# A change to a kernel

A Trainium2 kernel in raw Bass. Each change is traced through the code before it is run; then its result is given, and at the end why.

## The inputs

From the reference program:

~~~python
D_MODEL = 1024
BATCH = 1
SEQ = 256
DEPTH = 1
GRID_W = 64
CTX_LEN = 256
CHUNK = 128
RET_HEADS = 4
RET_DK = 128
RET_DV = 128
ML_HEADS = 4
ML_DH = 128
RET_W = RET_HEADS * RET_DK
RET_VW = RET_HEADS * RET_DV
ML_W = ML_HEADS * ML_DH
N_ML_GATES = 4 * ML_HEADS
FFN_HIDDEN = -((-8 * D_MODEL) // (3 * 256)) * 256
ROPE_BASE = 10000.0
EPS = 1e-6
IN_WIDTHS = (RET_W, RET_W, RET_VW, RET_VW, ML_W, ML_W, ML_W, ML_W, N_ML_GATES, D_MODEL, D_MODEL)
IN_COLS = sum(IN_WIDTHS)
DEPTH_2 = 2
NORM_EPS = 1e-6
NEG_INF = -1e30
A_HEADS = 8
A_KV_HEADS = 2
A_HEAD_DIM = 64
WINDOW = 128
A_BLOCK = 128
B_WIDTH = 512
B_GROUPS = 4
B_CHUNK = 128
C_HEADS = 8
C_Q_LORA = 384
C_KV_LORA = 256
C_NOPE = 64
C_ROPE = 32
C_V = 64
C_BLOCK = 128
D_WIDTH = 512
D_CONV = 3
N_EXPERTS = 16
EXPERT_FF = 1024
EC_FACTOR = 2
A_Q_W = A_HEADS * A_HEAD_DIM
A_KV_W = A_KV_HEADS * A_HEAD_DIM
EVEN_CTX_COLS = 2 * A_KV_W
EVEN_IN = EVEN_CTX_COLS + A_Q_W + 2 * B_WIDTH
EVEN_OUT = A_Q_W + B_WIDTH
def setup_inputs(seed=0):
    out = dict(first_inputs(seed))
    for name, value in second_inputs(seed + 1).items():
        if name != "x":
            out[name + "_2"] = value
    return out
def setup_inputs(seed=0):
    import zlib
    import numpy as np
    out = dict(_drawn_inputs(seed))
    spreads = {}
    factors = {'norm1_gain': 4.389,
     'norm2_gain': 7.098,
     'mod_b_2': 3.621,
     'norm2_g_2': 3.657,
     'ev_sink_2': 8.0,
     'ev_sgu_norm_g_2': 5.561,
     'ev_sgu_b_2': 2.891,
     'od_q_norm_g_2': 8.0,
     'od_w_uq_2': 2.916,
     'od_kv_norm_g_2': 8.0}
    for name, (base, spread) in spreads.items():
        noise = np.random.default_rng([zlib.crc32(name.encode()), seed]).standard_normal(out[name].shape)
        drawn = base * np.exp(spread * noise) if base else spread * noise
        out[name] = jnp.asarray(drawn.astype(out[name].dtype))
    for name, factor in factors.items():
        out[name] = (out[name] * factor).astype(out[name].dtype)
    return out
~~~

## The kernel

This version passes the check below. Parts that the changes do not touch are left out, as marked.

~~~python
from contextlib import ExitStack
import concourse.bass as bass
import numpy as np
from concourse import mybir
F32 = mybir.dt.float32
ACT = mybir.ActivationFunctionType
ALU = mybir.AluOpType
AX = mybir.AxisListType.X
P = 128
D = 1024
KD = D // P
N = 256
TC = N // P
HEADS = 4
# ... lines 15 to 17 left out
EARLY, SLOTS = 6, 7
# ... lines 19 to 25 left out
HD_SCALE = float(P) ** -0.5
# ... lines 27 to 100 left out
def weight_blocks(w):
# ... lines 102 to 106 left out
    ada, m_w, w_in = w["w_ada"][0], w["mod_w_2"], w["w_in"][0]
# ... lines 108 to 114 stand in the diff
            rows(m, ada if m[0] == "a" else m_w[1], int(m[1:]))
# ... lines 116 to 166 left out
    last = out[1, E - 1, 5].reshape(P, 4, 4, FF // 4)
# ... lines 168 to 171 left out
    for at, name in ((V_BADA, "b_ada"), (V_BM, "mod_b_2"), (V_N1, "norm1_gain"), (V_N2, "norm2_gain"),
                     (V_FG, "final_gain"), (V_C, "c"), (V_CC, "c_ctx"), (V_M1, "norm1_g_2"), (V_M2, "norm2_g_2"),
                     (V_FG2, "final_g_2"), (V_C2, "c_2"), (V_CC2, "c_ctx_2"), (V_EVB, "ev_sgu_b_2"),
                     (V_KV, "od_kv_norm_g_2"), (V_QN, "od_q_norm_g_2"), (V_CONV, "od_conv_w_2")):
# ... lines 176 to 211 left out
    def new(self, job, late=False):
        assert job not in self.place, job
        if late:
            b, self.next_late = self.next_late, 4 + (self.next_late - 3) % 4
        else:
            b, self.next_bank = self.next_bank, (self.next_bank + 1) % 8
        self.turns[b] += 1
        self.place[job] = (b, self.turns[b])
        return self.turns[b]
    def at(self, job):
        return self.place[job]
    def bank(self, job):
        return self.banks[:, self.at(job)[0], :]
    def is_free(self, job):
        b, turn = self.at(job)
        return self.drained[b], turn - 1
    def fills(self, job):
        return self.filled[self.at(job)[0]], 1
    def is_filled(self, job):
        b, turn = self.at(job)
        return self.filled[b], turn
    def is_drained(self, job):
        b, turn = self.at(job)
        return self.drained[b], turn
class Lane:
    def __init__(self, jobs, own, flag):
        self.jobs, self.own, self.flag = jobs, own, flag
        self.n, self.raised, self.last = 0, {}, None
    def steps(self):
        self.n += 1
        self.last = (self.own, self.n)
        return self.own, 1
    def raises(self, name):
        self.raised[name] = self.raised.get(name, 0) + 1
        self.last = (self.flag(name), self.raised[name])
        return self.flag(name), 1
    def frees(self, job):
        self.last = self.jobs.is_drained(job)
        return self.last[0], 1
def two_blocks(nc, t, widths, out):
    with ExitStack() as ctx:
# ... lines 253 to 255 left out
        def flag(name):
            if name not in semaphores:
                semaphores[name] = ctx.enter_context(nc.semaphore(name))
            return semaphores[name]
        ring = ctx.enter_context(nc.sbuf_tensor("ring", [P, SLOTS, 4096], F32))
        arena = sb("arena", 16384)
        xT = ctx.enter_context(nc.sbuf_tensor("xT", [P, KD, N], F32))
        cT = ctx.enter_context(nc.sbuf_tensor("cT", [P, KD, N], F32))
        hT = ctx.enter_context(nc.sbuf_tensor("hT", [P, 2, KD, N], F32))
# ... lines 265 to 277 left out
        def carve(at, *shape):
            n = int(np.prod(shape))
            assert at + n <= 16384, (at, shape)
            v = arena[:, at:at + n]
            if len(shape) == 1:
                return v
            names = "abcd"[:len(shape)]
            return v.rearrange(f"p ({' '.join(names)}) -> p {' '.join(names)}",
                               **dict(zip(names[1:], shape[1:])))
# ... lines 287 to 291 left out
        hlat, hctx = hT[:, 0], hT[:, 1]
# ... lines 293 to 311 left out
        vc_r = carve(4096, TC, 512)
        vc_m = carve(5120, TC, HEADS, P + 1)
# ... lines 314 to 316 left out
        rkT, mkT = carve(6160, HEADS, N), carve(7184, HEADS, N)
        rv, mv = carve(8208, TC, 512), carve(9232, TC, HEADS, P + 1)
# ... lines 319 to 342 left out
        e_cat = carve(9216, KD, 512)
        e_pT = [carve(13312 + 1024 * i, 2, 4, P) for i in range(2)]
        e_bias = hctx.rearrange("p k n -> p (k n)")[:, 512:1024].rearrange("p (g n) -> p g n", g=4)
        act_sum = [carve(9216 + 1024 * i, 4, N) for i in range(4)]
        weight_sum = [carve(13312 + 1024 * i, 4, N) for i in range(2)]
# ... lines 348 to 377 left out
        def late_work(l, e):
# ... lines 379 to 387 left out
            sums = [("cb", s, g, n) for g, n in at if at[g, n] == e for s in streams]
# ... lines 389 to 402 left out
        mk = carve(14816, N)
# ... lines 404 to 409 left out
        blocks, at = [], 0
# ... lines 411 to 414 left out
        index = {name: i for i, (name, _, _) in enumerate(blocks)}
        place, before, landed = {}, {}, {}
# ... lines 417 to 421 left out
        for name, _, _ in blocks:
# ... lines 423 to 440 left out
        jobs = Jobs(banks, filled, drained)
# ... lines 442 to 451 left out
        def arrives(name):
            return arrived[place[name]], landed[name]
# ... lines 454 to 459 left out
        def expert_rows(name):
# ... lines 461 to 471 left out
            base = carve(4096, 4096) if s == SLOTS else ring[:, s, :]
            return [base[:, FF * k:FF * k + FF] for k in range(4)]
# ... lines 474 to 477 left out
        def flat(a):
            names = "abcd"[:len(a.shape) - 1]
            return a.rearrange(f"p {' '.join(names)} -> p ({' '.join(names)})") if len(names) > 1 else a
        def columns(a, n):
            return a.unsqueeze(2).broadcast_to((a.shape[0], a.shape[1], n))
        def over(a, n):
# ... lines 484 to 504 stand in the diff
        ODD_TILES = [(0, j, c) for j in range(4) for c in range(TC)]
# ... lines 506 to 509 left out
        def _(eng):
            mm = nc.tensor.matmul
            def used(name, job):
                last_job[name] = job
            def filler(o, n):
                for _ in range(n):
# ... lines 516 to 549 left out
            def mods(l, b):
# ... lines 551 to 567 left out
            def sum_squares(tag, s):
# ... lines 569 to 571 left out
                for k in range(KD):
# ... lines 573 to 575 left out
                    ins = mm(o[:, 0:N], ones, hT[:, s, k, :], start=(k == 0), stop=(k == KD - 1))
                ins.then_inc(*jobs.fills(f"{tag}_ss{s}"))
            sum_squares.n = 0
            def scaled(name, k):
                eng.wait_ge(flag(name if k % 2 == 0 else f"{name}_v"), k // 2 + 1)
            def project(pieces, first=()):
                for j, (dst, terms) in enumerate(pieces):
                    for i, (a, b) in enumerate(terms):
                        if j == 0:
                            for name in first:
# ... lines 586 to 591 stand in the diff
            eng.wait_ge(flag("silu_c"), 1)
# ... lines 593 to 595 left out
            for b in range(4):
                mods("a", b)
# ... lines 598 to 600 left out
            def first_gates():
                eng.wait_ge(flag("gate_weights_in"), 16)
                for s in (1, 0):
                    eng.wait_ge(flag(f"h1_{s}"), 4)
                    eng.wait_ge(flag(f"h1_{s}_v"), 4)
                    if jobs.new(f"gate_parts{s}") > 1:
                        eng.wait_ge(*jobs.is_free(f"gate_parts{s}"))
                    o = jobs.bank(f"gate_parts{s}")
                    for r in range(2):
                        for g in range(4):
                            k = 2 * g + r
                            ins = mm(o[32 * g:32 * g + 32, 0:N], mg_w[:, k, :], hT[:, s, k, :],
                                     start=(r == 0), stop=(r == 1), skip_group_check=True)
                    ins.then_inc(*jobs.fills(f"gate_parts{s}"))
                for s in (1, 0):
                    eng.wait_ge(*jobs.is_drained(f"gate_parts{s}"))
                    if jobs.new(f"gates{s}") > 1:
# ... lines 618 to 624 stand in the diff
                    job = f"c_{n}{c}"
# ... lines 626 to 636 stand in the diff
                    turn("src_cols", [(64 * c, carve(G0 + 768 + 256 * 6, 256)[0:64, P * c:P * c + P]) for c in range(TC)]).then_inc(*jobs.fills("src_cols"))
# ... lines 638 to 645 left out
                    mm(o[:, 0:64], mc[0:64, :].broadcast_to((64, P)), ident[0:64, 0:64], start=True, stop=True).then_inc(*jobs.fills("mc_rep"))
                for c in range(TC):
                    job = f"x_{n}{c}"
# ... lines 649 to 662 stand in the diff
                if jobs.new(job) > 1:
                    eng.wait_ge(*jobs.is_free(job))
                o = jobs.bank(job)
# ... lines 666 to 672 stand in the diff
                    job = f"s_ml{d}{a}"
# ... lines 674 to 676 left out
                    project([(o[:, 129 * j:129 * j + 129],
                                      [(k_src[1][d][:, c, P * h:P * h + P], vc_m[:, c, h, :])
                                       for c in range(TC)]) for j, h in enumerate((2 * a, 2 * a + 1))]).then_inc(*jobs.fills(job))
            for n in ("rq", "mq", "rg", "mo"):
                eng.wait_ge(*arrives(n))
# ... lines 682 to 806 left out
            for b in range(KF // 2):
                eng.wait_ge(*arrives(f"fi{b}"))
                w = slot(f"fi{b}", 512)
                for a in range(2):
# ... lines 811 to 816 left out
                    project([(o[:, N * m:N * m + N],
                                      [(w[:, k, 256 * m + P * a:256 * m + P * a + P], hlat[:, k, :])
                                       for k in range(KD)]) for m in range(2)],
                            first=["h2_0"] if b + a == 0 else []).then_inc(*jobs.fills(job))
                used(f"fi{b}", job)
            eng.wait_ge(*jobs.is_drained(f"fi{KF - 1}"))
            for b in range(KD):
# ... lines 824 to 829 left out
                project([(o[:, 0:N], [(w[:, k, :], f_g[:, k, :]) for k in range(KF)])]).then_inc(*jobs.fills(job))
                used(f"fo{b}", job)
# ... lines 832 to 834 left out
            def even_kv(s):
                w = slot("ekv", 256)
                k_ins = project([(jobs.bank("e_k")[:, N * s:N * s + N], [(w[:, k, 0:P], hT[:, s, k, :]) for k in range(KD)])],
                                first=[f"h3_{s}"])
                o = jobs.bank("e_v")
                v_ins = project([(o[:, P * (2 * s + c):P * (2 * s + c) + P],
# ... lines 841 to 888 stand in the diff
            eng.wait_ge(*arrives("ekv"))
            even_kv(1)
            def conv_inputs(n, a):
                eng.wait_ge(*arrives(n))
# ... lines 893 to 897 left out
                project([(o[:, N * j:N * j + N],
                          [(w[:, k, P * (2 * a + j):P * (2 * a + j) + P], hlat[:, k, :])
# ... lines 900 to 1293 left out
            for s in (1, 0):
                for j in range(2):
                    ins = project([(jobs.bank(f"ock{j}")[:, N * s:N * s + N],
                                    [(w[:, k, P * j:P * j + P], hT[:, s, k, :]) for k in range(KD)])],
                                  first=[f"h5_{s}"] if j == 0 else [])
# ... lines 1299 to 1415 left out
        def _(eng):
            def load(name):
                _, cols, src = blocks[index[name]]
# ... lines 1419 to 1518 left out
        def _(eng):
# ... lines 1520 to 1542 left out
            def scale_shift(tag, s, L, c, which, hname):
                for a in range(4):
                    eng.wait_ge(flag(f"{tag}_divided{s}"), a + 1)
                    A(hT[:, s, 2 * a, :], hT[:, s, 2 * a, :], ACT.Identity, scale=gainA[:, s, 2 * a:2 * a + 1],
                      bias=shift_of(L, which, c, 2 * a)).then_inc(*act.raises(hname))
# ... lines 1548 to 1559 left out
                mod_copy("a", b)
# ... lines 1561 to 1566 stand in the diff
                eng.wait_ge(*act.last)
                A(dst, x, ACT.Abs).then_inc(*act.steps())
                eng.wait_ge(*act.last)
                A(dst, dst, ACT.Exp, scale=-1.0).then_inc(*act.steps())
                eng.wait_ge(*act.last)
                A(dst, dst, ACT.Ln, bias=ones[0:dst.shape[0], 0:1]).then_inc(*act.raises(flagged))
# ... lines 1573 to 1576 left out
            for i, s in enumerate((1, 0)):
                eng.wait_ge(flag("forget_rows"), i + 1)
                log_sigmoid_part(rL[0:64, :], rF[0:64, :], "log1p")
                eng.wait_ge(flag("stabilised"), i + 1)
# ... lines 1581 to 1614 stand in the diff
                A(decay[:, h, 0:N], phase[:, R_TS:R_TS + N], ACT.Exp, scale=lg[:, h:h + 1]).then_inc(*act.steps())
                ins = A(decay[:, h, N:2 * N], phase[:, R_ST:R_ST + N], ACT.Exp, scale=lg[:, 4 + h:5 + h])
                if h < HEADS - 1:
                    ins.then_inc(*act.steps())
            ins.then_inc(*act.raises("decays"))
            for n, dst in (("rq", rqT), ("mq", mqT)):
                for c in range(TC):
# ... lines 1622 to 1626 left out
                    A(flat(dst[:, 2 * c:2 * c + 2, :]), o[:, :], ACT.Copy).then_inc(*act.frees(f"x_{n}{c}"))
# ... lines 1628 to 1635 left out
            def ret_decays(h):
# ... lines 1637 to 1640 left out
                for d in range(2):
                    eng.wait_ge(*act.last)
                    A(q_ret[:, h % 2, d, :], phase[:, (R_T1, R_TR)[d]:(R_T1, R_TR)[d] + N], ACT.Exp,
                               scale=lg[:, 4 * d + h:4 * d + h + 1]).then_inc(*act.raises("ret_decay"))
# ... lines 1645 to 1717 left out
            def attention(tag, tiles, p, pT, scale, with_sink):
                T = len(tiles)
                for i in range(T + 2):
# ... lines 1721 to 1733 left out
                    if i < T:
# ... lines 1735 to 1740 left out
                        for y in range(2):
                            job = f"{tag}_s{i}{y}"
                            eng.wait_ge(*jobs.is_filled(job))
                            A(p[:, i % 2, y, 0:w], jobs.bank(job)[:, 0:w], ACT.Exp, bias=a[:, 2 + y:3 + y], scale=scale,
                              accum_out=a[:, 4 + y:5 + y]).then_inc(*act.frees(job))
                    if tag == "oa" and i in CONV_AT:
# ... lines 1747 to 1749 left out
                        A(flat(o_hh[:, 2 * a:2 * a + 2, :]), o[:, :], ACT.Copy).then_inc(*act.frees(f"{n}{a}"))
# ... lines 1751 to 1767 stand in the diff
            A(e_k, o[:, :], ACT.Copy).then_inc(*act.frees("e_k"))
            parts_copied("eq", 1)
            seven_last("eq", ACT.Copy)
            eng.wait_ge(*jobs.is_drained("eq_c"))
            eng.wait_ge(*act.last)
            for i in range(4):
                r, x = 32 * i, 32 * (i ^ 1)
                ins = A(e_swapped[r:r + 32, 0, :], e_k[x:x + 32, 0:N], ACT.Copy)
# ... lines 1776 to 1786 left out
            seven_last("ew", ACT.Copy)
            parts_copied("eu", 0, 1)
# ... lines 1789 to 1791 left out
            parts_copied("eu", 1)
            eng.wait_ge(flag("sgu_var"), 1)
            eng.wait_ge(*act.last)
            A(lnst[:, :, 2], lnst[:, :, 2], ACT.Sqrt, scale=1.0 / 512, bias=eps).then_inc(*act.raises("sgu_std"))
# ... lines 1796 to 1802 stand in the diff
            seven_last("eu", ACT.Gelu_apprx_tanh)
            attention("ea", EVEN_TILES, e_p, e_pT, 64.0 ** -0.5, True)
            def routed(l, streams, residuals):
# ... lines 1806 to 1813 left out
                sums = jobs.bank(f"rt{l}")[:, 0:34 * ns].rearrange("p (g e) -> p g e", e=17)[:, :, 16]
                A(rms4[:, 0:2 * ns], sums, ACT.Sqrt, scale=1.0 / D, bias=eps).then_inc(*act.raises("std"))
# ... lines 1816 to 1819 left out
                for s in streams:
                    for c in range(TC):
                        for a in range(2):
                            job = f"th{l}{s}{c}{a}"
                            eng.wait_ge(*jobs.is_filled(job))
                            A(tokens_of[:, 2 * s + c, 512 * a:512 * a + 512], jobs.bank(job)[:, :], ACT.Copy,
                              scale=rstd4[:, 2 * s + c:2 * s + c + 1]).then_inc(*act.frees(job))
# ... lines 1827 to 1964 left out
        def _(eng):
# ... lines 1966 to 1981 left out
            def mod_sum(l, b):
                name = f"{l}{b}"
                L = MODL[l]
                w = slot(name, D)
                eng.wait_ge(*arrives(name))
                ns = MOD_STREAMS[name]
                for s in range(ns):
                    rows = sil_rows[0 if l == "a" else 2 + s]
                    for c in range(4):
                        eng.wait_ge(*dve.last)
                        STT(w[:, c, :] if s == ns - 1 else mod_junk, w[:, c, :], 1.0, rows, ALU.mult, ALU.mult,
                            accum_out=mod[:, L, 4 * b + c, s:s + 1]).then_inc(*dve.steps())
                v = V_BADA + 4 * b if l == "a" else V_BM + 48 * (L - 1) + 4 * b
                eng.wait_ge(*dve.last)
                for s in range(ns):
                    m = mod[:, L, 4 * b:4 * b + 4, s]
                    ins = TT(m, m, vec[:, v:v + 4], ALU.add)
                ins.then_inc(*dve.raises("mods_summed"))
# ... lines 2000 to 2066 left out
            for s in range(2):
                gains(s, 0, s, 1, V_N1)
# ... lines 2069 to 2076 stand in the diff
            STT(lg, lg_raw, 0.0, segs[:, 0:8], ALU.min, ALU.subtract).then_inc(*dve.steps())
# ... lines 2078 to 2087 left out
            TS(small[:, 104:120], small[:, 104:120], HD_SCALE, None, ALU.mult).then_inc(*dve.steps())
# ... lines 2089 to 2133 left out
            def ctx_keys(m, c):
                job = f"c_{('rk', 'mk')[m]}{c}"
                eng.wait_ge(*jobs.is_filled(job))
                o = jobs.bank(job)
                for d in range(2):
                    w = src_ret[:, d, c, :] if m == 0 else wcols[:, c, 32 * d:32 * d + 4]
# ... lines 2140 to 2147 stand in the diff
            eng.wait_ge(*dve.last)
            V.tensor_tensor_scan(rC[0:64, :], zero[0:64, :], rG[0:64, :], mc[0:64, :], ALU.add, ALU.max).then_inc(*dve.steps())
# ... lines 2150 to 2152 left out
            TT(rG[0:64, :], rB[0:64, :], rC[0:64, :], ALU.add).then_inc(*dve.raises("stabilised"))
# ... lines 2154 to 2160 stand in the diff
                         ALU.mult).then_inc(*dve.frees("src_cols"))
# ... lines 2162 to 2164 left out
            eng.wait_ge(*jobs.is_filled("mc_rep"))
# ... lines 2166 to 2172 stand in the diff
            mod_sum("a", 11)
            for b in (4, 5, 6, 7):
                mod_sum("c", b)
            for d in range(2):
                eng.wait_ge(*jobs.is_filled(f"s_ret{d}"))
                o = jobs.bank(f"s_ret{d}")
                V.tensor_copy(flat(s_ret[:, d, :, :]), o[:, :]).then_inc(*dve.frees(f"s_ret{d}"))
            for d in range(2):
                for a in range(2):
                    eng.wait_ge(*jobs.is_filled(f"s_ml{d}{a}"))
                    o = jobs.bank(f"s_ml{d}{a}")
                    V.tensor_copy(flat(s_ml[:, d, 2 * a:2 * a + 2, :]), o[:, 0:258]).then_inc(*dve.frees(f"s_ml{d}{a}"))
# ... lines 2185 to 2342 left out
            def attention(tag, tiles, scale, mask, with_sink, dst):
                T = len(tiles)
                for i in range(T + PV_BEHIND + 1):
# ... lines 2346 to 2356 left out
                    if i < T:
# ... lines 2358 to 2374 left out
                        if with_sink:
                            STT(a[:, 2:4], a[:, 0:2], -scale, neg_sink[:, j:j + 5:4], ALU.mult, ALU.min).then_inc(*dve.steps())
                            eng.wait_ge(*dve.last)
                            TT(a[:, 6:8], a[:, 2:4], sink[:, j:j + 5:4], ALU.add).then_inc(*dve.raises(f"neg_max_{tag}"))
                        else:
                            TS(a[:, 2:4], a[:, 0:2], -scale, None, ALU.mult).then_inc(*dve.raises(f"neg_max_{tag}"))
                    if 1 <= i <= T:
# ... lines 2382 to 2385 left out
                        if with_sink:
                            eng.wait_ge(*dve.last)
                            TT(a[:, 4:6], a[:, 4:6], a[:, 6:8], ALU.add).then_inc(*dve.steps())
                        eng.wait_ge(*dve.last)
                        V.reciprocal(a[:, 0:2], a[:, 4:6]).then_inc(*dve.raises(f"reciprocal_{tag}"))
            gains(0, 1, 0, 1, V_M1)
# ... lines 2392 to 2416 stand in the diff
            V.tensor_copy(flat(e_v), o[:, :]).then_inc(*dve.frees("e_v"))
            rest_added("eq")
# ... lines 2419 to 2489 left out
            def quarters_added(name, between):
# ... lines 2491 to 2496 left out
                quarter_added(name, 0, 0, "x").then_inc(*dve.frees(f"{name}_x"))
                eng.wait_ge(flag("part_pe"), 4 * i + 2)
                quarter_added(name, 0, 1, "a").then_inc(*dve.raises("part_copied"))
                eng.wait_ge(flag("part_pe"), 4 * i + 3)
                quarter_added(name, 1, 1, "c").then_inc(*dve.raises("part_copied"))
                eng.wait_ge(flag("part_pe"), 4 * i + 4)
                eng.wait_ge(*dve.last)
                quarter_added(name, 1, 1, "a").then_inc(*dve.raises("part_added"))
                eng.wait_ge(*jobs.is_filled(f"{name}_c"))
                eng.wait_ge(*dve.last)
                quarter_added(name, 0, 1, "c").then_inc(*dve.frees(f"{name}_c"))
                eng.wait_ge(*jobs.is_filled(f"{name}_a"))
# ... lines 2509 to 2515 stand in the diff
            quarters_added("eo1", lambda: router_biased(0, (0, 1)))
# ... lines 2517 to 2725 left out
        def _(eng):
# ... lines 2727 to 2735 left out
            eng.wait_ge(*pool.last)
# ... lines 2737 to 2742 stand in the diff
                    left, right = decay[:, :, 0:P], decay[:, :, 3 * P:4 * P]
                    eng.wait_ge(*pool.last)
                    G.tensor_tensor(left, left, over(tri_le, HEADS), ALU.mult).then_inc(*pool.steps())
                    eng.wait_ge(*pool.last)
                    G.tensor_tensor(right, right, over(tri_ge, HEADS), ALU.mult).then_inc(*pool.steps())
                    eng.wait_ge(*pool.last)
                    G.tensor_tensor(left, left, right, ALU.add).then_inc(*pool.steps())
# ... lines 2750 to 2770 left out
            G.tensor_tensor(ml, ml, mo, ALU.mult).then_inc(*pool.raises("ml_gated"))
# ... lines 2772 to 2794 stand in the diff
            eng.wait_ge(flag("even_consts_in"), 16)
# ... lines 2796 to 2802 left out
            fourth_summed("ew")
            weights_summed("eu")
# ... lines 2805 to 2861 left out
~~~

## The check

Each version is built for the chip and then run in the instruction-level simulator with its race detector on. The run must end, and the outputs must be finite and agree with the reference within bounds. A version can fail by a data race, a semaphore race, a deadlock, NaN or inf, wrong values, a read of memory that it has not written, or a refusal by the build. The simulator fills memory that was never written with NaN and refuses most reads of bytes that still belong to an earlier tile.

## Change 1, to the kernel above

~~~diff
--- before.py
+++ after.py
@@ -108,7 +108,7 @@
     offs = {"rq": 0, "rk": 512, "rv": 1024, "rg": 1536, "mq": 2048, "mk": 2560, "mv": 3072, "mo": 3584}
     for b in range(4):
         w8(f"a{b}", ada, 512 * b, 512)
-    for n, mods in (("rk", "a4 a5"), ("rv", "a6 a7 a8"), ("mk", "a9 a10 a11"), ("mv", "c4 c5 c6"),
+    for n, mods in (("rv", "a4 a5"), ("mv", "a6 a7 a8"), ("rk", "a9 a10 a11"), ("mk", "c4 c5 c6"),
                     ("rq", "c7 c8"), ("mq", ""), ("rg", ""), ("mo", "c9")):
         w8(n, w_in, offs[n], 512)
         for m in mods.split():
@@ -484,21 +484,32 @@
             return a.unsqueeze(1).broadcast_to((a.shape[0], n, a.shape[1]))
         def quarters(a):
             return [[a[:, 4 * r:4 * r + 4, N * c:N * c + N] for c in range(2)] for r in range(2)]
-        SEVEN = ("eq", "ew", "eu", "eo0", "eo1")
+        SEVEN = ("rv", "mv", "eq", "ew", "eu", "eo0", "eo1")
+        first_sum = [carve(1024 * i, 4, N) for i in range(4)]
+        first_weight_sum = [carve(6160 + 1024 * i, 4, N) for i in range(2)]
         out_sum = [carve(0, 4, N), carve(1024, 4, N), carve(8192, 4, N), hlat[:, 4:8]]
         def seven_inputs(name):
+            if name in ("rv", "mv"):
+                return [[hctx[:, 0:4], hctx[:, 4:8]], [hlat[:, 0:4], hlat[:, 4:8]]], first_sum, 0
             if name in ("eq", "ew", "eu"):
-                return [[hctx[:, 0:4], hctx[:, 4:8]], [hlat[:, 0:4], hlat[:, 4:8]]], act_sum, 0
-            return [[e_cat[:, 4:8, N * s:N * s + N], e_cat[:, 0:4, N * s:N * s + N]] for s in (1, 0)], out_sum, 4
+                return [[hctx[:, 0:4], hctx[:, 4:8]], [hlat[:, 0:4], hlat[:, 4:8]]], act_sum, 4
+            return [[e_cat[:, 4:8, N * s:N * s + N], e_cat[:, 0:4, N * s:N * s + N]] for s in (1, 0)], out_sum, 8
         def seven_weights(name):
             w = quarters(slot(name, 512))
             return w[::-1] if name in ("eo0", "eo1") else w
         def seven_homes(name):
+            if name in ("rv", "mv"):
+                homes = (vc_r, rv) if name == "rv" else (vc_m, mv)
+                if name == "rv":
+                    return [[x[:, :, N * c:N * c + N] for c in range(2)] for x in homes]
+                return [[x[:, :, 2 * c:2 * c + 2, 0:P] for c in range(2)] for x in homes]
             x = {"eq": e_q, "ew": e_w, "eu": e_u}[name]
             if name == "ew":
                 return [[x[:, 2 * (1 - r):2 * (1 - r) + 2, N * c:N * c + N] for c in range(2)] for r in range(2)]
             return [[x[:, 2 * c:2 * c + 2, N * (1 - r):N * (1 - r) + N] for c in range(2)] for r in range(2)]
-        def two_tiles(o):
+        def two_tiles(o, name=""):
+            if name == "mv":
+                return o.rearrange("p (j h n) -> p j h n", j=2, h=2)
             return o.rearrange("p (j n) -> p j n", j=2)
         block = ctx.enter_context(nc.Block())
         EVEN_TILES = [(s, j, c) for s in range(2) for j in range(4) for c in range(TC)]
@@ -586,6 +597,51 @@
                                 scaled(name, i)
                         ins = mm(dst, a, b, start=(i == 0), stop=(i == len(terms) - 1))
                 return ins
+            def quarter_product(name, job, a, b, first, last):
+                o = jobs.bank(job)
+                for j in range(2):
+                    for k in range(4):
+                        lhs, rhs = (a, b) if name in ("rv", "mv", "ew") else (b, a)
+                        if name == "rv" and first and j == 0:
+                            scaled("h1_1", k if last is False else 4 + k)
+                        ins = mm(o[:, N * j:N * j + N], lhs[:, k, P * j:P * j + P], rhs[:, k, :],
+                                 start=first and j + k == 0, stop=last and k == 3, skip_group_check=True)
+                return ins
+            def seven_begun(name):
+                eng.wait_ge(*arrives(name))
+                for part in "acx":
+                    if jobs.new(f"{name}_{part}") > 1 and part != "c":
+                        eng.wait_ge(*jobs.is_free(f"{name}_{part}"))
+                w, a = seven_weights(name), seven_inputs(name)[0]
+                if name == "eo0":
+                    for g in range(4):
+                        eng.wait_ge(*jobs.is_drained(f"em{g}"))
+                quarter_product(name, f"{name}_a", a[0][0], w[0][0], True, False).then_inc(flag("part_pe"), 1)
+                if name == "eo0":
+                    for j in range(8):
+                        eng.wait_ge(*jobs.is_drained(f"ea_o{j}"))
+                quarter_product(name, f"{name}_x", a[0][1], w[1][0], True, True).then_inc(*jobs.fills(f"{name}_x"))
+            def seven_ended(name):
+                i = SEVEN.index(name)
+                w, (a, (s1, s2, s3, s4), base) = seven_weights(name), seven_inputs(name)
+                sums = first_weight_sum if name in ("rv", "mv") else weight_sum
+                eng.wait_ge(flag("activations_summed"), base + 2)
+                eng.wait_ge(flag("weights_summed"), 4 * i + 2)
+                eng.wait_ge(flag("part_copied"), 3 * i + 1)
+                quarter_product(name, f"{name}_a", s2, sums[1], False, False).then_inc(flag("part_pe"), 1)
+                if jobs.at(f"{name}_c")[1] > 1:
+                    eng.wait_ge(*jobs.is_free(f"{name}_c"))
+                quarter_product(name, f"{name}_c", s1, sums[0], True, False).then_inc(flag("part_pe"), 1)
+                eng.wait_ge(flag("activations_summed"), base + 4)
+                eng.wait_ge(flag("weights_summed"), 4 * i + 3)
+                eng.wait_ge(flag("part_copied"), 3 * i + 2)
+                quarter_product(name, f"{name}_a", s3, w[0][1], False, False).then_inc(flag("part_pe"), 1)
+                eng.wait_ge(flag("part_copied"), 3 * i + 3)
+                quarter_product(name, f"{name}_c", s4, w[1][1], False, True).then_inc(*jobs.fills(f"{name}_c"))
+                eng.wait_ge(flag("weights_summed"), 4 * i + 4)
+                eng.wait_ge(flag("part_added"), i + 1)
+                quarter_product(name, f"{name}_a", a[1][1], w[0][0], False, True).then_inc(*jobs.fills(f"{name}_a"))
+                used(name, f"{name}_a")
             def token_major(o, s, c, w):
                 return [(o[:, :], [(hT[:, s, k, P * c:P * c + P], w[:, k, :]) for k in range(KD)])]
             eng.wait_ge(flag("consts_in"), 16)
@@ -618,7 +674,12 @@
                         eng.wait_ge(*jobs.is_free(f"gates{s}"))
                     mm(jobs.bank(f"gates{s}")[:, 0:N], mg_spread, mg_part[s],
                        start=True, stop=True).then_inc(*jobs.fills(f"gates{s}"))
-            for n in ("rk", "rv", "mk", "mv"):
+            seven_begun("rv")
+            first_gates()
+            seven_ended("rv")
+            seven_begun("mv")
+            seven_ended("mv")
+            for n in ("rk", "mk"):
                 eng.wait_ge(*arrives(n))
                 w = slot(n, 512)
                 for c in range(TC):
@@ -626,11 +687,8 @@
                     if jobs.new(job) > 1:
                         eng.wait_ge(*jobs.is_free(job))
                     o = jobs.bank(job)
-                    project(token_major(o, 1, c, w),
-                            first=["h1_1"] if n == "rk" and c == 0 else []).then_inc(*jobs.fills(job))
-                    if n == "rk" and c == 0:
-                        first_gates()
-                if n == "rv":
+                    project(token_major(o, 1, c, w)).then_inc(*jobs.fills(job))
+                if n == "rk":
                     eng.wait_ge(flag("source_rows"), 1)
                     if jobs.new("src_cols") > 1:
                         eng.wait_ge(*jobs.is_free("src_cols"))
@@ -649,14 +707,11 @@
                     if jobs.new(job) > 1:
                         eng.wait_ge(*jobs.is_free(job))
                     o = jobs.bank(job)
-                    if n[1] == "v":
-                        project(token_major(o, 0, c, w)).then_inc(*jobs.fills(job))
-                    else:
-                        project([(o[:, N * j:N * j + N],
-                                          [(w[:, k, P * (2 * c + j):P * (2 * c + j) + P], hlat[:, k, :])
-                                           for k in range(KD)]) for j in range(2)]).then_inc(*jobs.fills(job))
+                    project([(o[:, N * j:N * j + N],
+                              [(w[:, k, P * (2 * c + j):P * (2 * c + j) + P], hlat[:, k, :])
+                               for k in range(KD)]) for j in range(2)]).then_inc(*jobs.fills(job))
                 used(n, job)
-            for n in ("c_rk1", "c_rv1"):
+            for n in ("c_rk1", "rv_x", "rv_c", "rv_a"):
                 eng.wait_ge(*jobs.is_drained(n))
             for d in range(2):
                 job = f"s_ret{d}"
@@ -666,7 +721,7 @@
                 project([(o[:, P * h:P * h + P],
                                   [(k_src[0][d][:, c, P * h:P * h + P], vc_r[:, c, P * h:P * h + P])
                                    for c in range(TC)]) for h in range(HEADS)]).then_inc(*jobs.fills(job))
-            for n in ("c_mk1", "c_mv1"):
+            for n in ("c_mk1", "mv_x", "mv_c", "mv_a"):
                 eng.wait_ge(*jobs.is_drained(n))
             for d in range(2):
                 for a in range(2):
@@ -841,48 +896,6 @@
                                   [(hT[:, s, k, P * c:P * c + P], w[:, k, P:2 * P]) for k in range(KD)])
                                  for c in range(TC)])
                 return k_ins, v_ins
-            def quarter_product(name, job, a, b, first, last):
-                o = jobs.bank(job)
-                for j in range(2):
-                    for k in range(4):
-                        lhs, rhs = (a, b) if name == "ew" else (b, a)
-                        ins = mm(o[:, N * j:N * j + N], lhs[:, k, P * j:P * j + P], rhs[:, k, :],
-                                 start=first and j + k == 0, stop=last and k == 3, skip_group_check=True)
-                return ins
-            def seven_begun(name):
-                eng.wait_ge(*arrives(name))
-                for part in "acx":
-                    if jobs.new(f"{name}_{part}") > 1 and part != "c":
-                        eng.wait_ge(*jobs.is_free(f"{name}_{part}"))
-                w, a = seven_weights(name), seven_inputs(name)[0]
-                if name == "eo0":
-                    for g in range(4):
-                        eng.wait_ge(*jobs.is_drained(f"em{g}"))
-                quarter_product(name, f"{name}_a", a[0][0], w[0][0], True, False).then_inc(flag("part_pe"), 1)
-                if name == "eo0":
-                    for j in range(8):
-                        eng.wait_ge(*jobs.is_drained(f"ea_o{j}"))
-                quarter_product(name, f"{name}_x", a[0][1], w[1][0], True, True).then_inc(*jobs.fills(f"{name}_x"))
-            def seven_ended(name):
-                i = SEVEN.index(name)
-                w, (a, (s1, s2, s3, s4), base) = seven_weights(name), seven_inputs(name)
-                eng.wait_ge(flag("activations_summed"), base + 2)
-                eng.wait_ge(flag("weights_summed"), 4 * i + 2)
-                eng.wait_ge(flag("part_copied"), 3 * i + 1)
-                quarter_product(name, f"{name}_a", s2, weight_sum[1], False, False).then_inc(flag("part_pe"), 1)
-                if jobs.at(f"{name}_c")[1] > 1:
-                    eng.wait_ge(*jobs.is_free(f"{name}_c"))
-                quarter_product(name, f"{name}_c", s1, weight_sum[0], True, False).then_inc(flag("part_pe"), 1)
-                eng.wait_ge(flag("activations_summed"), base + 4)
-                eng.wait_ge(flag("weights_summed"), 4 * i + 3)
-                eng.wait_ge(flag("part_copied"), 3 * i + 2)
-                quarter_product(name, f"{name}_a", s3, w[0][1], False, False).then_inc(flag("part_pe"), 1)
-                eng.wait_ge(flag("part_copied"), 3 * i + 3)
-                quarter_product(name, f"{name}_c", s4, w[1][1], False, True).then_inc(*jobs.fills(f"{name}_c"))
-                eng.wait_ge(flag("weights_summed"), 4 * i + 4)
-                eng.wait_ge(flag("part_added"), i + 1)
-                quarter_product(name, f"{name}_a", a[1][1], w[0][0], False, True).then_inc(*jobs.fills(f"{name}_a"))
-                used(name, f"{name}_a")
             for n in ("e_k", "e_v"):
                 if jobs.new(n) > 1:
                     eng.wait_ge(*jobs.is_free(n))
@@ -1561,6 +1574,18 @@
             eng.wait_ge(flag("first_gains"), 1)
             affine(1, 0, 1, 0, "h1_1")
             affine(0, 0, 0, 0, "h1_0")
+            def parts_copied(name, first=0, last=3):
+                i = SEVEN.index(name)
+                d = seven_homes(name)
+                for n in range(first, last):
+                    home, part = ((d[0][0], "a"), (d[0][1], "a"), (d[1][1], "c"))[n]
+                    eng.wait_ge(flag("part_pe"), 4 * i + n + 1)
+                    A(home, two_tiles(jobs.bank(f"{name}_{part}"), name), ACT.Copy).then_inc(flag("part_copied"), 1)
+            def seven_last(name, how):
+                job = f"{name}_a"
+                eng.wait_ge(*jobs.is_filled(job))
+                A(seven_homes(name)[1][0], two_tiles(jobs.bank(job), name), how).then_inc(*act.frees(job))
+            parts_copied("rv", 0, 1)
             eng.wait_ge(*jobs.is_filled("gate_parts0"))
             A(mg_part[0], jobs.bank("gate_parts0")[:, 0:N], ACT.Copy).then_inc(*act.frees("gate_parts0"))
             def log_sigmoid_part(dst, x, flagged):
@@ -1581,34 +1606,24 @@
                 eng.wait_ge(*act.last)
                 if s == 1:
                     A(rC[0:64, :], rG[0:64, :], ACT.Exp, bias=neg_mc[0:64, :]).then_inc(*act.raises("row_exp"))
+                    parts_copied("rv", 1)
                 else:
                     A(rG[0:64, :], rG[0:64, :], ACT.Exp, scale=-1.0).then_inc(*act.raises("row_exp"))
             def turned_halves(n, a, o, scale):
                 y = ret_swapped[n][:, a, :]
                 A(y[0:64, :], o[64:128, :], ACT.Copy, scale=scale)
                 A(y[64:128, :], o[0:64, :], ACT.Copy, scale=scale).then_inc(*act.raises(f"ret_swapped_{n}"))
-            for n, dst in (("rk", rkT), ("rv", rv), ("mk", mkT), ("mv", mv)):
-                for c in range(TC):
-                    if n == "rv":
-                        eng.wait_ge(*jobs.is_filled(f"c_rv{c}"))
-                        o = jobs.bank(f"c_rv{c}")
-                        A(vc_r[:, c, :], o[:, :], ACT.Copy).then_inc(*act.frees(f"c_rv{c}"))
-                    if n == "mv":
-                        eng.wait_ge(*jobs.is_filled(f"c_mv{c}"))
-                        o = jobs.bank(f"c_mv{c}")
-                        A(vc_m[:, c, :, 0:P], o[:, :].rearrange("p (h d) -> p h d", h=HEADS), ACT.Copy).then_inc(*act.frees(f"c_mv{c}"))
+            seven_last("rv", ACT.Copy)
+            parts_copied("mv")
+            seven_last("mv", ACT.Copy)
+            for n, dst in (("rk", rkT), ("mk", mkT)):
                 for c in range(TC):
                     job = f"x_{n}{c}"
                     eng.wait_ge(*jobs.is_filled(job))
                     o = jobs.bank(job)
                     if n == "rk":
                         turned_halves(n, c, o, HD_SCALE)
-                    if n[1] == "k":
-                        A(flat(dst[:, 2 * c:2 * c + 2, :]), o[:, :], ACT.Copy, scale=HD_SCALE).then_inc(*act.frees(job))
-                    elif n == "rv":
-                        A(rv[:, c, :], o[:, :], ACT.Copy).then_inc(*act.frees(job))
-                    else:
-                        A(mv[:, c, :, 0:P], o[:, :].rearrange("p (h d) -> p h d", h=HEADS), ACT.Copy).then_inc(*act.frees(job))
+                    A(flat(dst[:, 2 * c:2 * c + 2, :]), o[:, :], ACT.Copy, scale=HD_SCALE).then_inc(*act.frees(job))
             eng.wait_ge(*jobs.is_filled("s_ml11"))
             eng.wait_ge(*act.last)
             for h in range(HEADS):
@@ -1751,17 +1766,6 @@
             squares(0, xT, chunks="x1_ready")
             stds("e1", 0)
             scale_shift("e1", 0, 1, 0, 0, "h3_0")
-            def parts_copied(name, first=0, last=3):
-                i = SEVEN.index(name)
-                d = seven_homes(name)
-                for n in range(first, last):
-                    home, part = ((d[0][0], "a"), (d[0][1], "a"), (d[1][1], "c"))[n]
-                    eng.wait_ge(flag("part_pe"), 4 * i + n + 1)
-                    A(home, two_tiles(jobs.bank(f"{name}_{part}")), ACT.Copy).then_inc(flag("part_copied"), 1)
-            def seven_last(name, how):
-                job = f"{name}_a"
-                eng.wait_ge(*jobs.is_filled(job))
-                A(seven_homes(name)[1][0], two_tiles(jobs.bank(job)), how).then_inc(*act.frees(job))
             parts_copied("eq", 0, 1)
             eng.wait_ge(*jobs.is_filled("e_k"))
             o = jobs.bank("e_k")
@@ -1796,7 +1800,7 @@
             du = seven_homes("eu")
             eng.wait_ge(*jobs.is_drained("eu_x"))
             A(du[0][0], du[0][0], ACT.Gelu_apprx_tanh).then_inc(*act.raises("w_activated"))
-            eng.wait_ge(flag("part_added"), 3)
+            eng.wait_ge(flag("part_added"), SEVEN.index("eu") + 1)
             A(du[1][1], du[1][1], ACT.Gelu_apprx_tanh).then_inc(*act.raises("w_activated"))
             eng.wait_ge(*jobs.is_drained("eu_c"))
             A(du[0][1], du[0][1], ACT.Gelu_apprx_tanh).then_inc(*act.raises("w_activated"))
@@ -2069,8 +2073,40 @@
             raise_after("first_gains")
             affine(1, 0, 1, 0, "h1_1_v")
             affine(0, 0, 0, 0, "h1_0_v")
+            def activations_summed(first, base, which=(0, 1, 2, 3)):
+                s1, s2, s3, s4 = first
+                for i in which:
+                    if i in (1, 3):
+                        eng.wait_ge(flag("activations_summed"), base + (1, 2)[i // 2])
+                    if i == 0:
+                        ins = TT(s1, hlat[:, 0:4], hlat[:, 4:8], ALU.add)
+                    elif i == 1:
+                        ins = TT(s2, s1, hctx[:, 0:4], ALU.subtract)
+                    elif i == 2:
+                        ins = TT(s3, hctx[:, 0:4], hlat[:, 0:4], ALU.subtract)
+                    else:
+                        ins = TT(s4, hctx[:, 4:8], s2, ALU.subtract)
+                    ins.then_inc(*dve.raises("activations_summed"))
+            def first_added(name):
+                d = seven_homes(name)
+                eng.wait_ge(flag("part_copied"), 3 * SEVEN.index(name) + 1)
+                eng.wait_ge(*jobs.is_filled(f"{name}_x"))
+                TT(d[0][0], d[0][0], two_tiles(jobs.bank(f"{name}_x"), name), ALU.add).then_inc(*dve.frees(f"{name}_x"))
+            def rest_added(name):
+                d = seven_homes(name)
+                i = SEVEN.index(name)
+                eng.wait_ge(flag("part_copied"), 3 * i + 3)
+                eng.wait_ge(flag("part_pe"), 4 * i + 4)
+                TT(d[1][1], d[1][1], two_tiles(jobs.bank(f"{name}_a"), name), ALU.add).then_inc(*dve.raises("part_added"))
+                eng.wait_ge(*jobs.is_filled(f"{name}_c"))
+                TT(d[0][1], d[0][1], two_tiles(jobs.bank(f"{name}_c"), name), ALU.add).then_inc(*dve.frees(f"{name}_c"))
             eng.wait_ge(*jobs.is_filled("gate_parts1"))
             V.tensor_copy(mg_part[1], jobs.bank("gate_parts1")[:, 0:N]).then_inc(*dve.frees("gate_parts1"))
+            for h, hv in (("h1_0", "h1_0_v"), ("h1_1", "h1_1_v")):
+                eng.wait_ge(flag(h), 4)
+                eng.wait_ge(flag(hv), 4)
+            activations_summed(first_sum, 0)
+            first_added("rv")
             mod_sum("a", 4)
             eng.wait_ge(flag("log1p"), 1)
             eng.wait_ge(*dve.last)
@@ -2140,8 +2176,7 @@
                     ins = TT(k_src[m][d][:, c, :].rearrange("p (h n) -> p h n", h=HEADS),
                              o[:, :].rearrange("p (h n) -> p h n", h=HEADS), columns(w, P), ALU.mult)
                 ins.then_inc(*dve.frees(job))
-            for c in range(TC):
-                ctx_keys(0, c)
+            rest_added("rv")
             gate_rows(0, 1)
             eng.wait_ge(*dve.last)
             TT(rG[0:64, :], rI[0:64, :], rB[0:64, :], ALU.subtract).then_inc(*dve.steps())
@@ -2154,7 +2189,12 @@
             eng.wait_ge(flag("row_exp"), 2)
             unflip(row_e[0:64, :], rG[0:64, :])
             raise_after("rows_done")
+            first_added("mv")
             mod_sum("a", 5)
+            rest_added("mv")
+            mod_sum("a", 6)
+            for c in range(TC):
+                ctx_keys(0, c)
             eng.wait_ge(*jobs.is_filled("src_cols"))
             o = jobs.bank("src_cols")
             TS(wcols[:], o[:, 0:128].rearrange("p (c n) -> p c n", c=TC)[:, :, 0:36], HD_SCALE, None,
@@ -2166,7 +2206,7 @@
             o = jobs.bank("mc_rep")
             V.tensor_copy(mc_rep, o[:, 0:64]).then_inc(*dve.frees("mc_rep"))
             raise_after("mc_rep")
-            for b in (6, 7, 8, 9, 10):
+            for b in (7, 8, 9, 10):
                 mod_sum("a", b)
             for c in range(TC):
                 ctx_keys(1, c)
@@ -2392,25 +2432,7 @@
             scale_shift("e1", 0, xT, 1, 0, "h3_0_v")
             eng.wait_ge(flag("h3_0"), 4)
             eng.wait_ge(flag("h3_0_v"), 4)
-            TT(act_sum[0], hlat[:, 0:4], hlat[:, 4:8], ALU.add).then_inc(*dve.raises("activations_summed"))
-            eng.wait_ge(flag("activations_summed"), 1)
-            TT(act_sum[1], act_sum[0], hctx[:, 0:4], ALU.subtract).then_inc(*dve.raises("activations_summed"))
-            TT(act_sum[2], hctx[:, 0:4], hlat[:, 0:4], ALU.subtract).then_inc(*dve.raises("activations_summed"))
-            eng.wait_ge(flag("activations_summed"), 2)
-            TT(act_sum[3], hctx[:, 4:8], act_sum[1], ALU.subtract).then_inc(*dve.raises("activations_summed"))
-            def first_added(name):
-                d = seven_homes(name)
-                eng.wait_ge(flag("part_copied"), 3 * SEVEN.index(name) + 1)
-                eng.wait_ge(*jobs.is_filled(f"{name}_x"))
-                TT(d[0][0], d[0][0], two_tiles(jobs.bank(f"{name}_x")), ALU.add).then_inc(*dve.frees(f"{name}_x"))
-            def rest_added(name):
-                d = seven_homes(name)
-                i = SEVEN.index(name)
-                eng.wait_ge(flag("part_copied"), 3 * i + 3)
-                eng.wait_ge(flag("part_pe"), 4 * i + 4)
-                TT(d[1][1], d[1][1], two_tiles(jobs.bank(f"{name}_a")), ALU.add).then_inc(*dve.raises("part_added"))
-                eng.wait_ge(*jobs.is_filled(f"{name}_c"))
-                TT(d[0][1], d[0][1], two_tiles(jobs.bank(f"{name}_c")), ALU.add).then_inc(*dve.frees(f"{name}_c"))
+            activations_summed(act_sum, 4)
             first_added("eq")
             eng.wait_ge(*jobs.is_filled("e_v"))
             o = jobs.bank("e_v")
@@ -2509,7 +2531,7 @@
                 quarter_added(name, 1, 0, "a").then_inc(*dve.frees(f"{name}_a"))
             def rest_of_sums():
                 TT(o3, a11, a21, ALU.subtract).then_inc(*dve.raises("activations_summed"))
-                eng.wait_ge(flag("activations_summed"), 6)
+                eng.wait_ge(flag("activations_summed"), 10)
                 TT(o4, a12, o2, ALU.subtract).then_inc(*dve.raises("activations_summed"))
                 router_scaled(0, (0, 1))
             quarters_added("eo0", rest_of_sums)
@@ -2737,6 +2759,27 @@
             G.memset(mv[:], 1.0).then_inc(*pool.steps())
             eng.wait_ge(*pool.last)
             G.memset(vc_m[:], 1.0).then_inc(*pool.raises("small_set"))
+            def weights_summed(name):
+                i = SEVEN.index(name)
+                w = seven_weights(name)
+                t1, t2 = first_weight_sum if name in ("rv", "mv") else weight_sum
+                eng.wait_ge(*arrives(name))
+                if i > 0:
+                    eng.wait_ge(flag("part_pe"), 4 * i)
+                G.tensor_tensor(t1, w[0][1], w[0][0], ALU.subtract).then_inc(*pool.raises("weights_summed"))
+                eng.wait_ge(*pool.last)
+                G.tensor_tensor(t2, w[1][1], t1, ALU.subtract).then_inc(*pool.raises("weights_summed"))
+                G.tensor_tensor(w[0][1], w[1][1], w[0][1], ALU.subtract).then_inc(*pool.raises("weights_summed"))
+                eng.wait_ge(*pool.last)
+            def fourth_summed(name):
+                w = seven_weights(name)
+                eng.wait_ge(flag("part_pe"), 4 * SEVEN.index(name) + 1)
+                G.tensor_tensor(w[0][0], w[1][0], (first_weight_sum if name in ("rv", "mv") else weight_sum)[1], ALU.subtract).then_inc(*pool.raises("weights_summed"))
+                eng.wait_ge(*pool.last)
+            weights_summed("rv")
+            fourth_summed("rv")
+            weights_summed("mv")
+            fourth_summed("mv")
             for i, (n, x) in enumerate((("rk", rkT), ("rq", rqT))):
                 if n == "rq":
                     eng.wait_ge(flag("decays"), 1)
@@ -2772,23 +2815,6 @@
             for n in range(KD):
                 eng.wait_ge(*jobs.is_drained(f"up{n}"))
                 G.tensor_tensor(merged[:, n, :], merged[:, n, :], sig_m[:, n, :], ALU.add).then_inc(*pool.raises("merged"))
-            def weights_summed(name):
-                i = SEVEN.index(name)
-                w = seven_weights(name)
-                t1, t2 = weight_sum
-                eng.wait_ge(*arrives(name))
-                if i > 0:
-                    eng.wait_ge(flag("part_pe"), 4 * i)
-                G.tensor_tensor(t1, w[0][1], w[0][0], ALU.subtract).then_inc(*pool.raises("weights_summed"))
-                eng.wait_ge(*pool.last)
-                G.tensor_tensor(t2, w[1][1], t1, ALU.subtract).then_inc(*pool.raises("weights_summed"))
-                G.tensor_tensor(w[0][1], w[1][1], w[0][1], ALU.subtract).then_inc(*pool.raises("weights_summed"))
-                eng.wait_ge(*pool.last)
-            def fourth_summed(name):
-                w = seven_weights(name)
-                eng.wait_ge(flag("part_pe"), 4 * SEVEN.index(name) + 1)
-                G.tensor_tensor(w[0][0], w[1][0], weight_sum[1], ALU.subtract).then_inc(*pool.raises("weights_summed"))
-                eng.wait_ge(*pool.last)
             weights_summed("eq")
             fourth_summed("eq")
             weights_summed("ew")
~~~

### Trace

1. Hunks in diff order.
- Block list: loads now run rv, a4 a5, mv, a6 a7 a8, rk, a9 a10 a11, mk, c4 c5 c6.
- Helpers: SEVEN gains rv and mv in front. `first_sum` is arena 0..4096, `first_weight_sum` is 6160..8208. Homes are vc_r/rv and vc_m/mv. Bases become 0, 4, 8.
- PE: the seven-product helpers move up. rv and mv run through them with `first_gates` between. rk and mk keep the token path. The s_ret and s_ml waits name the new jobs.
- ACT: `parts_copied` and `seven_last` move up, and the old rv/mv evacuation goes. `part_added` 3 becomes an index.
- DVE: `activations_summed`, `first_added` and `rest_added` move up. `ctx_keys(0, c)` moves behind the mv work. Wait 6 becomes 10.
- Pool: `weights_summed` and `fourth_summed` move up behind `small_set`, and run for rv and mv.

2. Algebra for rv. a[0] is hctx halves and a[1] is hlat halves. s1=A21+A22, s2=s1−A11, s3=A11−A21, s4=A12−s2; t1=B12−B11, t2=B22−t1, t3=B22−B12, and w[0][0] becomes B21−t2. Bank a holds A11B11, then +s2t2, then +s3t3, then +A22(B21−t2). Bank c holds s1t1, then +s4B22. The homes get d00=A11B11+x, d01=(A11B11+s2t2)+c, d11=s1t1+(a after s3t3), d10=final a. With x=A12B21 these are the four Winograd outputs. Row 0 goes to vc and row 1 to rv, so context and latent land correctly.

3. Layout. For rv and mv `lhs` is the activation, so out tile j holds tokens 128j..128j+127 and 256 columns. `x[:, :, N*c:N*c+N]` is [128,2,256] and matches `two_tiles`. For mv `x[:, :, 2*c:2*c+2, 0:P]` is [128,2,2,128] with steps 516, 129, 1, and PSUM is viewed as (j h n). Is this legal? It is three free dims. The Trainium skill's SBUF page gives partitions as a separate channel count beside the step/count pairs, and its scalar-operand page gives `s3s3d3_tt` 3-D patterns. Three free dims fit. Only one input of each TT is in PSUM, as its PSUM page requires. Column 128 of vc_m and mv keeps its 1.0.

4. First use of h1_1. `scaled("h1_1", k if last is False else 4 + k)`: product a (last False) waits for chunks 0..3, product x (last True) for 4..7. Later calls with first True (the c product) only repeat satisfied waits. `activations_summed` reads hlat and hctx after h1_0, h1_0_v, h1_1 and h1_1_v all reach 4. Closed.

5. Semaphore counts. part_pe: rv 1..4, mv 5..8, eq 9..12, and each wait is 4*i+n. part_copied: rv 1..3, mv 4..6, eq from 7; waits are 3*i+n. weights_summed: rv 1..4, mv 5..8. part_added: rv 1, mv 2, eq 3, ew 4, eu 5, and the ACT wait is `SEVEN.index("eu") + 1` = 5. activations_summed: rv and mv share 1..4, eq gives 5..8, eo 9..12; o4 needs o2, the tenth, hence 10. All agree. The lines that form o1 and o2 are left out; whether they hold another literal count does not show.

6. Deadlock, rv. PE: part_pe 1, x filled, gate_parts1 and gate_parts0 filled, then waits for their drains. ACT: copies d00 on part_pe 1, then drains gate_parts0. DVE: drains gate_parts1, makes the four sums, then `first_added`. No cycle. `seven_ended` needs weights_summed 2 and 3 (Pool needs only rv's arrival), and part_copied 1. weights_summed 4 needs part_pe 1. PE reaches part_pe 2 and 3.

7. ACT reaches `parts_copied("rv", 1)` after stabilised 1. Does DVE raise stabilised 1 before blocking in `rest_added("rv")`? The printed DVE rows after it are `gate_rows(0, 1)`, the second stream, scanning from mc; the first stream's lines are left out but stand before it. `rest_added` then gets part_copied 3 and part_pe 4, raises part_added 1, and PE finishes rv_a. ACT's second pass waits for forget_rows 2 and stabilised 2, which DVE gives after `rest_added`. It then takes `seven_last("rv")`. Closed on what is printed.

8. mv and banks. Let rv_a, rv_c, rv_x be banks b, b+1, b+2. The four gate jobs take b+3..b+6, mv_a b+7, mv_c b, mv_x b+1. mv_x waits for rv_c's drain (DVE in `rest_added`, already past). mv_c waits for rv_a's drain, done by ACT in `seven_last("rv")` before `parts_copied("mv")`. DVE's `first_added("mv")` needs part_copied 4, which ACT gives on part_pe 5. Pool's mv sums wait for part_pe 4, and the fourth for part_pe 5. Everything progresses.

9. PSUM conflicts. Bank a is read by ACT after part_pe 1 and 2, and PE's next writes wait for part_copied 1 and 2. DVE reads a after part_pe 4, and PE's last write waits for part_added. Bank c is read after part_pe 3, and its next write waits for part_copied 3. The first matmul alone has start, which clears the bank's bits, so tile j=1 overwrites; no second group opens in that bank. Closed.

10. Memory reuse. t1 and t2 lie on rkT and mkT. ACT writes rkT only on x_rk filled, which PE issues after mv, and PE's last mv product waited for weights_summed 8, Pool's last read of t2. Does Pool overwrite t1 early for mv? It waits for part_pe 4, after both reads (2 and 3). In-place w[0][0] waits for the PE read at 4*i+1; t3 into w[0][1] follows t1's wait. `first_sum` is only 0..4096; the names carved there are left out. Printed writers of k_src run in `ctx_keys` after c_rk is filled, hence after mv. Earlier tenants do not show.

11. memset of mv and vc_m against ACT's copies. ACT writes mv homes after its forget_rows loop, as the old copies did. The mv copies also follow part_pe 5, itself behind Pool's rv sums, which are queued behind the memsets. The direct small_set wait is in left-out lines.

12. Consumers. s_ret waits for c_rk1, rv_x, rv_c, rv_a: vc_r's halves end in rv_x and rv_c drains, and rv's in rv_a and part_added 1. s_ml likewise. With the moved `ctx_keys(0, c)`, PE's src_cols needs source_rows, raised by DVE no later than before relative to the c_rk drains. rk reuses a slot only after an earlier block is spent; with six in rotation that is a4, released through `mods_summed`. mods keep the order a4..a11, c4, so mods_summed counts hold.

13. Weighing. No printed line gives a cycle, a stale count or an unordered access. The riskiest new access is Pool's in-place change of ring weights, closed by part_pe 4*i+1 before it and weights_summed 4*i+4 after it. What remains is unseen: arena tenants under `first_sum` and any literal count in left-out lines. The forecast is a pass.

Verdict before the run: it passes the check (chance of passing: 75 in 100).

### Result

The version passed the check.

## Why change 1 passed

A near version failed with a data race:

~~~text
RaceCondition: Single-core race (core 0)
READ(arena) without proper synchronization with prior op WRITE(arena) which is Activation instruction #220, but this READ is only synchronized with Activation instructions through #218.
Prior Instruction I-7923 : ACT Activation wait:S[part_pe]>=19 out=[dt.float32@arena_set+4096:[[16384, 128], [512, 2], [1, 256]]] in=[dt.float32@banks_set+1024:[[4096, 128], [1, 512]], 0, 1, 0] func=ActivationFunctionType.Copy  update:S[part_copied]++1
[cut]
~~~

From that version to this one:

~~~diff
--- before.py
+++ after.py
@@ -1801,5 +1801,5 @@
             eng.wait_ge(*jobs.is_drained("eu_x"))
             A(du[0][0], du[0][0], ACT.Gelu_apprx_tanh).then_inc(*act.raises("w_activated"))
-            eng.wait_ge(flag("part_added"), 3)
+            eng.wait_ge(flag("part_added"), SEVEN.index("eu") + 1)
             A(du[1][1], du[1][1], ACT.Gelu_apprx_tanh).then_inc(*act.raises("w_activated"))
             eng.wait_ge(*jobs.is_drained("eu_c"))
~~~

The change could most easily have broken where an old constant counted the old `SEVEN`. `rest_added` raises `part_added` once per name. Before the change eu was third; with rv and mv in front the counts are rv 1, mv 2, eq 3, ew 4, eu 5. The line `eng.wait_ge(flag("part_added"), SEVEN.index("eu") + 1)` waits for 5.

The near version kept 3, which eq already meets. The message's prior write waits for `part_pe` 19 = 4*4+2+1. That is eu's copy with n = 2, into `du[1][1]`, and it raises `part_copied` to 15. The reader is not named; it is likely the in-place Gelu on `du[1][1]`, on the same engine. With 5 the order holds: DVE's `rest_added("eu")` waits for `part_copied` 3*4+3 = 15, adds bank a, and raises `part_added` 5; only then does ACT read. With 3, ACT waits neither for its own copy nor for DVE's add, so the Gelu could also act on an incomplete sum (not run as a value test).

The rule is in the message: a read must be synchronized with the earlier write. If the reader is that Gelu, this holds even on one engine. In the kernel before the change, the literal 3 was eu's own count and gave the same protection.

On a chip. No chip run of this version is shown, and a pass in the simulator leaves that open.

The trace in hindsight. The forecast was right. Step 5 decided it: it counts `part_added` through eu as 5 and matches that to the new wait, the one place where the near version fails. Steps 5, 7, 10, 11 and 12 rested in part on left-out lines: other literal counts, the first stabiliser pass, earlier tenants under `first_sum`, the direct `small_set` wait, and the ring rotation and `source_rows` order. The pass settles these doubts for the simulator only.

To carry over. When names are put in front of a list whose index sets semaphore targets, recount every literal wait on those semaphores: a stale lower count is met early and silently drops the ordering, including that of an engine with its own earlier write.
